# A change to a kernel

A Trainium2 kernel in Tile. Each change is traced through the code before it is run; then its result is given, and at the end why.

## The inputs

From the reference program:

~~~python
D_MODEL = 1024
BATCH = 1
SEQ = 1024
DEPTH = 1
DEC_BATCH = 8
DEC_SEQ = 8
PAST_LEN = 8192
PAGE_SIZE = 128
D_MIX = 2 * D_MODEL
HG_WIDTH = D_MIX // 2
HG_DK = 128
HG_DV = 128
HG_HEADS = HG_WIDTH // HG_DV
HG_CHUNK = 16
M_WIDTH = D_MIX - HG_WIDTH
M_HEADDIM = 64
M_HEADS = M_WIDTH // M_HEADDIM
M_DSTATE = 128
M_GROUPS = 2
M_CONV = 4
M_CHUNK = 128
M_CONV_DIM = M_WIDTH + 2 * M_GROUPS * M_DSTATE
D_FF = 4 * D_MODEL
NORM_EPS = 1e-5
SPLITS = (HG_HEADS * HG_DK, HG_HEADS * HG_DK, HG_WIDTH, HG_WIDTH, M_WIDTH, M_CONV_DIM, M_HEADS)
D_IN_PROJ = sum(SPLITS)
SPLIT_POINTS = tuple(sum(SPLITS[:i + 1]) for i in range(len(SPLITS) - 1))
kernel_name = 'hymba_hgrn2_ssd_decoder_step'
_drawn_inputs = setup_inputs
def setup_inputs(seed: int = 0) -> dict:
    key = jax.random.key(seed)
    ks = jax.random.split(key, 24)
    nrm = jax.random.normal
    dt0 = jnp.exp(jax.random.uniform(ks[10], (DEPTH, M_HEADS), minval=math.log(1e-3), maxval=math.log(1e-1)))
    return {
        'x_prompt': nrm(ks[0], (BATCH, SEQ, D_MODEL), jnp.float32),
        'x_sample': nrm(ks[1], (DEC_BATCH, DEC_SEQ, D_MODEL), jnp.float32),
        'state_hgrn': 0.5 * nrm(ks[2], (DEPTH, DEC_BATCH, HG_HEADS, HG_DK, HG_DV), jnp.float32),
        'state_ssm': 0.3 * nrm(ks[3], (DEPTH, DEC_BATCH, M_HEADS, M_HEADDIM, M_DSTATE), jnp.float32),
        'state_conv': nrm(ks[4], (DEPTH, DEC_BATCH, M_CONV - 1, M_CONV_DIM), jnp.float32),
        'hg_lb_logits': 0.1 * nrm(ks[5], (DEPTH + 1, HG_HEADS * HG_DK), jnp.float32),
        'ln1': 1.0 + 0.02 * nrm(ks[6], (DEPTH, D_MODEL), jnp.float32),
        'w_in': nrm(ks[7], (DEPTH, D_MODEL, D_IN_PROJ), jnp.float32) * D_MODEL ** -0.5,
        'hg_norm': 1.0 + 0.02 * nrm(ks[8], (DEPTH, HG_HEADS, HG_DV), jnp.float32),
        'conv_w': nrm(ks[9], (DEPTH, M_CONV, M_CONV_DIM), jnp.float32) * M_CONV ** -0.5,
        'conv_b': 0.02 * nrm(ks[11], (DEPTH, M_CONV_DIM), jnp.float32),
        'dt_bias': dt0 + jnp.log(-jnp.expm1(-dt0)),
        'a_log': jnp.log(jax.random.uniform(ks[12], (DEPTH, M_HEADS), minval=1.0, maxval=16.0)),
        'd_skip': 1.0 + 0.1 * nrm(ks[13], (DEPTH, M_HEADS), jnp.float32),
        'm_norm': 1.0 + 0.02 * nrm(ks[14], (DEPTH, M_WIDTH), jnp.float32),
        'w_out': nrm(ks[15], (DEPTH, D_MIX, D_MODEL), jnp.float32) * D_MIX ** -0.5,
        'ln2': 1.0 + 0.02 * nrm(ks[16], (DEPTH, D_MODEL), jnp.float32),
        'w_up': nrm(ks[17], (DEPTH, D_MODEL, D_FF), jnp.float32) * D_MODEL ** -0.5,
        'w_down': nrm(ks[18], (DEPTH, D_FF, D_MODEL), jnp.float32) * D_FF ** -0.5,
        'ln_f': 1.0 + 0.02 * nrm(ks[19], (D_MODEL,), jnp.float32),
    }
def setup_inputs(seed=0):
    import zlib
    import numpy as np
    out = dict(_drawn_inputs(seed))
    spreads = {}
    factors = {'hg_norm': 8.0, 'm_norm': 4.87, 'ln2': 3.599, 'ln_f': 2.845}
    for name, (base, spread) in spreads.items():
        noise = np.random.default_rng([zlib.crc32(name.encode()), seed]).standard_normal(out[name].shape)
        drawn = base * np.exp(spread * noise) if base else spread * noise
        out[name] = __import__('jax').numpy.asarray(drawn.astype(out[name].dtype))
    for name, factor in factors.items():
        out[name] = (out[name] * factor).astype(out[name].dtype)
    return out
~~~

## The kernel

This version passes the check below. Parts that the changes do not touch are left out, as marked.

~~~python
from contextlib import ExitStack
import concourse.bass as bass
import concourse.tile as tile
from concourse import mybir
F32 = mybir.dt.float32
F32R = mybir.dt.float32r
U32 = mybir.dt.uint32
AF = mybir.ActivationFunctionType
ALU = mybir.AluOpType
AX = mybir.AxisListType
PSUM = bass.MemoryType.PSUM
DRAM = bass.MemoryType.DRAM
P = 128
D = 1024
KO = D // P
SEQ = 1024
NB = 8
TS = 8
NS = NB * TS
T = SEQ + NS
NC = SEQ // P
NT = NC + 1
DFF = 4096
NH = 8
MH = 16
HD = 64
XBC = 1536
C_Q, C_F, C_I, C_G, C_Z, C_X, C_DT = 0, 1024, 2048, 3072, 4096, 5120, 6656
# ... lines 29 to 43 left out
def bc(ap, axis, n):
    a = ap.unsqueeze(axis)
    shape = list(a.shape)
    shape[axis] = n
    return a.broadcast_to(shape)
class Kernel:
# ... lines 50 to 52 left out
    def nm(self, s):
        self.uid += 1
        return f"{s}_{self.uid}"
# ... lines 56 to 61 left out
    def setup(self):
        nc, a = self.nc, self.a
        nc.scalar.preload_act_table_set("natural_log_exp_and_others")
        cst = self.cst = self.ctx.enter_context(self.tc.tile_pool(name="cst", bufs=1))
        self.dr = self.ctx.enter_context(self.tc.tile_pool(name="dr", bufs=1, space=DRAM))
        self.w = self.ctx.enter_context(self.tc.tile_pool(name="w", bufs=3))
        self.io = self.ctx.enter_context(self.tc.tile_pool(name="io", bufs=4))
        self.ps = self.ctx.enter_context(self.tc.tile_pool(name="ps", bufs=3, space=PSUM))
# ... lines 70 to 77 left out
        self.szd = dr.tile([T, D], F32, name="szd")
# ... lines 79 to 83 left out
        self.xtd = dr.tile([T, D], F32, name="xtd")
        self.bcd = dr.tile([4, P, T], F32, name="bcd")
        self.btd = dr.tile([2, T, P], F32, name="btd")
        self.cumd = dr.tile([P, P], F32, name="cumd")
# ... lines 88 to 96 left out
    def params(self):
        nc, a, cst = self.nc, self.a, self.cst
        if True:
            pp = cst
            rows = pp.tile([100, P], F32, name="prows")
# ... lines 102 to 133 left out
    def rstd(self, pool, ss, n, count, name):
        nc = self.nc
        rows = ss.shape[0]
        ms = pool.tile([rows, n], F32, name=self.nm(name + "m"), tag=name + "m")
        y = pool.tile([rows, n], F32, name=self.nm(name + "y"), tag=name + "y")
        t = pool.tile([rows, n], F32, name=self.nm(name + "t"), tag=name + "t")
        nc.vector.tensor_scalar(out=ms, in0=ss, scalar1=1.0 / count, scalar2=EPS, op0=ALU.mult, op1=ALU.add)
        nc.scalar.activation(y, ms, AF.Ln)
        nc.scalar.activation(y, y, AF.Exp, scale=-0.5)
# ... lines 143 to 147 left out
    def sigmoid_from_exp(self, t):
# ... lines 149 to 151 left out
        nc.scalar.activation(t, t, AF.Exp, scale=-1.0)
# ... lines 153 to 170 left out
    def split(self, hi, lo, x, engine=None):
        nc = self.nc
        nc.scalar.copy(hi, x)
        (engine or nc.vector).tensor_tensor(out=lo, in0=x, in1=hi.bitcast(F32), op=ALU.subtract)
    def mm3(self, ps, sh, sl, mh, ml, start, stop):
        nc = self.nc
        nc.tensor.matmul(ps, sh, mh, start=start, stop=False)
        nc.tensor.matmul(ps, sh, ml, start=False, stop=False)
        return nc.tensor.matmul(ps, sl, mh, start=False, stop=stop)
# ... lines 180 to 183 left out
    def stacked(self, pool, x, n, name):
# ... lines 185 to 187 left out
        nc.vector.tensor_tensor(out=out[NS:P], in0=x[NS:P], in1=out[NS:P].bitcast(F32), op=ALU.subtract)
        return out
    def per_sequence(self, pool, hi, lo, name, tag=None):
# ... lines 191 to 193 left out
        gp.tensor_tensor(out=oh, in0=bc(hi.bitcast(F32), 1, NB), in1=bc(self.seqm, 2, P), op=ALU.mult)
        gp.tensor_tensor(out=ol, in0=bc(lo[0:NS].bitcast(F32), 1, NB), in1=bc(self.seqm[0:NS], 2, P), op=ALU.mult)
# ... lines 196 to 204 left out
    def mm_stacked(self, ps, st, mh, ml):
        self.nc.tensor.matmul(ps, st, mh, start=True, stop=False)
        self.nc.tensor.matmul(ps, st[0:NS], ml, start=False, stop=True)
    def gemm_fm(self, wt, xh, xl, nk, evac, wcol=0, blocks=BLOCKS, tag="mm"):
        cols = slice(wcol, wcol + P)
        for n0, n in blocks:
            ps = self.ps.tile([P, 512], F32, name=self.nm("mm"), tag=tag, bufs=3)
            for k in range(nk):
                hi, lo = wt(k)
                self.mm3(ps[:, :n], hi[:, cols], lo[:, cols], xh(k, n0, n), xl(k, n0, n), k == 0, k == nk - 1)
            evac(ps, n0, n)
    def gemm_fm_k(self, wt, xh, xl, nk, evac, tag, blocks=BLOCKS):
        ps = [self.ps.tile([P, 512], F32, name=self.nm("mk"), tag=tag, bufs=3) for _ in blocks]
        for k in range(nk):
            hi, lo = wt(k)
# ... lines 220 to 227 left out
    def token_tile(self, s0, i):
        nc, a = self.nc, self.a
        rows = P if i < NC else NS
        R = slice(0, rows)
        sl = slice(i * P, i * P + rows)
# ... lines 233 to 235 left out
        nc.scalar.activation(sq[R], x[R], AF.Square, accum_out=ss[R])
        r = self.rstd(s0, ss[R], 1, D, f"r{rows}")
        rb = s0.tile([P, P], F32, name=self.nm("rb"), tag="rb", bufs=2)
        nc.vector.tensor_scalar(out=rb[R], in0=self.ones[R], scalar1=r, scalar2=None, op0=ALU.mult)
        xT = s0.tile([P, KO, P], F32, name=self.nm("xT"), tag="xT", bufs=2)
        for hf in range(2):
            pt = self.ps.tile([P, 4, P], F32, name=self.nm("tp"), tag="tp", bufs=2)
            for j in range(4):
                k = 4 * hf + j
                nc.tensor.transpose(pt[:, j, R], x[R, k * P:(k + 1) * P], self.ident[R, R])
            if hf == 0 or i > 1:
                nc.scalar.copy(xT[:, 4 * hf:4 * hf + 4, R], pt[:, :, R])
            else:
                nc.vector.tensor_copy(xT[:, 4 * hf:4 * hf + 4, R], pt[:, :, R])
        pb = self.ps.tile([P, 512], F32, name=self.nm("pb"), tag="sm", bufs=3)
        nc.tensor.matmul(pb[:, R], rb[R], self.ident[R, R], start=True, stop=True)
        h = s0.tile([P, KO, P], F32, name=self.nm("h"), tag="h", bufs=2)
        for k in range(KO):
            nc.vector.scalar_tensor_tensor(out=h[:, k, R], in0=xT[:, k, R], scalar=self.ln1[:, k:k + 1],
                                           in1=pb[:, R], op0=ALU.mult, op1=ALU.mult)
            nc.scalar.copy(self.hh[k][:, sl], h[:, k, R])
            nc.gpsimd.tensor_tensor(out=self.hl[k][:, sl], in0=h[:, k, R], in1=self.hh[k][:, sl].bitcast(F32),
                                    op=ALU.subtract)
            if i == NC:
                nc.scalar.copy(self.hh[k][:, T:], self.hl[k][:, sl].bitcast(F32))
        for c, s_ in self.places(i):
            nc.sync.dma_start(self.xTd[:, :, c].rearrange("k p t -> p k t"), xT[:, :, s_])
    def places(self, i):
        if i < NC:
            c = i // 4 * TH + i % 4 * P
            return [(slice(c, c + P), slice(0, P))]
        n = NS // 2
        return [(slice(h * TH + SEQ // 2, (h + 1) * TH), slice(h * n, (h + 1) * n)) for h in range(2)]
    def tm_weight(self, cols):
        nc, w = self.nc, self.w
        tot = sum(n for _, n in cols)
        parts = []
        for hf in range(2):
            raw = w.tile([P, 4, tot], F32, name=self.nm("wr"), tag="wr", bufs=2)
            o = 0
            for c0, n in cols:
                nc.sync.dma_start(raw[:, :, o:o + n], self.a["w_in"][0, hf * 512:(hf + 1) * 512, c0:c0 + n]
                                  .rearrange("(k p) c -> p k c", p=P))
# ... lines 279 to 285 stand in the diff
        for k in range(KO):
            hi, lo = wt(k)
            if i < NC:
                self.mm3(ps[:, :tot], self.hh[k][:, sl], self.hl[k][:, sl], hi, lo, k == 0, k == KO - 1)
            else:
# ... lines 291 to 302 stand in the diff
        if j == 0:
            self.token_tile(s0, 0)
        wt = wt or self.tm_weight([(C_I + v0, v1 - v0)])
        for i in range(NT):
            if j == 0 and i > 0:
# ... lines 308 to 333 stand in the diff
            xs = a["x_sample"].rearrange("b t d -> (b t) d")
            self.xin = []
            for i in range(NT):
                x = s0.tile([P, D], F32, name=self.nm("x"), tag="x", bufs=4)
                if i < NC:
# ... lines 339 to 342 left out
                if i == 0:
                    wt = self.tm_weight([(C_DT, MH), (C_I, 260 - MH)])
                    self.first_gain(s0)
                if i == 3:
                    dtb = s0.tile([P, MH], F32, name="dtb", bufs=1)
                    nc.sync.dma_start(dtb, a["dt_bias"][0].partition_broadcast(P))
                    nega = s0.tile([P, MH], F32, name="nega", bufs=1)
# ... lines 350 to 356 stand in the diff
        nc = self.nc
        crow = s0.tile([24, XBC], F32, name="crow", bufs=1)
        nc.sync.dma_start(crow, self.a["state_conv"][0].rearrange("b j c -> (b j) c"))
        pt = self.ps.tile([P, 12, 24], F32, name="phist", tag="tp", bufs=2)
        for f in range(12):
# ... lines 362 to 364 left out
    def dt_math(self, s0, nega):
        nc, cst = self.nc, self.cst
        dt = self.dtt
        m = s0.tile([P, NT, MH], F32, name="dtm", bufs=1)
        e = s0.tile([P, NT, MH], F32, name="dte", bufs=1)
        u = s0.tile([P, NT, MH], F32, name="dtu", bufs=1)
# ... lines 371 to 373 left out
        nc.scalar.activation(e, e, AF.Exp)
        nc.vector.tensor_scalar(out=u, in0=e, scalar1=1.0, scalar2=None, op0=ALU.add)
        nc.vector.tensor_tensor(out=m, in0=m, in1=e, op=ALU.add)
        l = s0.tile([P, NT, MH], F32, name="dtl", bufs=1)
        nc.scalar.activation(l, u, AF.Ln)
        nc.vector.tensor_scalar(out=u, in0=u, scalar1=-1.0, scalar2=None, op0=ALU.add)
        nc.vector.tensor_tensor(out=e, in0=e, in1=u, op=ALU.subtract)
# ... lines 381 to 383 left out
        nc.scalar.activation(nega, nega, AF.Exp)
        la = s0.tile([P, NT, MH], F32, name="la", bufs=1)
        nc.vector.tensor_tensor(out=la, in0=dt, in1=bc(nega, 1, NT), op=ALU.mult)
        nc.vector.tensor_scalar(out=la, in0=la, scalar1=-1.0, scalar2=None, op0=ALU.mult)
        self.tri = cst.tile([P, P], F32, name="tri")
        nc.gpsimd.affine_select(out=self.tri, in_=self.ones, pattern=[[1, P]], compare_op=ALU.is_ge,
                                fill=0.0, base=0, channel_multiplier=-1)
        self.sameb = cst.tile([NS, NB, TS], F32, name="sameb")
        ones3 = self.ones[0:NS, 0:NS].rearrange("p (b t) -> p b t", b=NB)
        nc.gpsimd.affine_select(out=self.sameb, in_=ones3, pattern=[[-TS, NB], [0, TS]],
                                compare_op=ALU.is_ge, fill=0.0, base=0, channel_multiplier=1)
        nc.gpsimd.affine_select(out=self.sameb, in_=self.sameb, pattern=[[TS, NB], [0, TS]],
                                compare_op=ALU.is_ge, fill=0.0, base=TS - 1, channel_multiplier=-1)
        self.trib = cst.tile([NS, NS], F32, name="trib")
        nc.gpsimd.tensor_tensor(out=self.trib, in0=self.sameb.rearrange("p b t -> p (b t)"),
                                in1=self.tri[0:NS, 0:NS], op=ALU.mult)
        sameb = self.sameb.rearrange("p b t -> p (b t)")
        pc = self.ps.tile([P, 512], F32, name="pcum", tag="sm", bufs=3)
        nc.tensor.matmul(pc[:, 0:P], self.tri, la[:, 0:NC, :].rearrange("p c h -> p (c h)"), start=True, stop=True)
        nc.tensor.matmul(pc[0:NS, P:P + MH], self.trib, la[0:NS, NC, :], start=True, stop=True)
        nc.tensor.matmul(pc[:, 256:256 + P], self.ones, la[:, 0:NC, :].rearrange("p c h -> p (c h)"),
                         start=True, stop=True)
        nc.tensor.matmul(pc[0:NS, 256 + P:256 + P + MH], sameb, la[0:NS, NC, :], start=True, stop=True)
        self.cum = cst.tile([P, NT, MH], F32, name="cum")
        self.te = cst.tile([P, NT, MH], F32, name="te")
        self.fs = cst.tile([P, NT, MH], F32, name="fs")
        self.cd = cst.tile([P, NC, MH], F32, name="cd")
        cum, te = self.cum, self.te
        nc.vector.tensor_copy(cum[:, 0:NC, :], pc[:, 0:P].rearrange("p (c h) -> p c h", h=MH))
        nc.vector.tensor_copy(cum[0:NS, NC, :], pc[0:NS, P:P + MH])
        nc.vector.tensor_tensor(out=te[:, 0:NC, :], in0=pc[:, 256:256 + P].rearrange("p (c h) -> p c h", h=MH),
                                in1=cum[:, 0:NC, :], op=ALU.subtract)
        nc.vector.tensor_tensor(out=te[0:NS, NC, :], in0=pc[0:NS, 256 + P:256 + P + MH], in1=cum[0:NS, NC, :],
                                op=ALU.subtract)
        nc.scalar.activation(self.cd, pc[:, 256:256 + P].rearrange("p (c h) -> p c h", h=MH), AF.Exp)
        for sl in ((slice(0, P), slice(0, NC)), (slice(0, NS), slice(NC, NT))):
            nc.scalar.activation(te[sl[0], sl[1], :], te[sl[0], sl[1], :], AF.Exp)
            nc.scalar.activation(self.fs[sl[0], sl[1], :], cum[sl[0], sl[1], :], AF.Exp)
        self.cds = cst.tile([P, MH // 2, NB], F32, name="cds")
# ... lines 423 to 427 left out
        nc.gpsimd.affine_select(out=sm2, in_=ones3, pattern=[[-NS, 2], [-TS, NB]],
                                compare_op=ALU.is_ge, fill=0.0, base=0, channel_multiplier=1)
        nc.gpsimd.affine_select(out=sm2, in_=sm2, pattern=[[NS, 2], [TS, NB]],
                                compare_op=ALU.is_ge, fill=0.0, base=TS - 1, channel_multiplier=-1)
        nc.gpsimd.tensor_tensor(out=self.seqm, in0=sm2[:, 0], in1=sm2[:, 1], op=ALU.add)
        lae = s0.tile([NS, MH, HD], F32, name="lae", bufs=1)
        nc.gpsimd.tensor_copy(lae, bc(la[0:NS, NC, :], 2, HD))
        pd = self.ps.tile([P, 512], F32, name="pcds", tag="sm", bufs=3)
        for hp in range(MH // 2):
            nc.tensor.matmul(pd[:, hp * NB:(hp + 1) * NB], lae[:, 2 * hp:2 * hp + 2, :].rearrange("p h d -> p (h d)"),
                             bm, start=True, stop=True)
        nc.scalar.activation(self.cds, pd[:, 0:MH // 2 * NB].rearrange("p (a b) -> p a b", b=NB), AF.Exp)
        pt = self.ps.tile([P, 512], F32, name="pcumT", tag="tp", bufs=2)
        nc.tensor.transpose(pt[:, 0:P], cum[:, 0:NC, :].rearrange("p c h -> p (c h)"), self.ident)
        nc.tensor.transpose(pt[0:MH, P:P + NS], cum[0:NS, NC, :], self.ident[0:NS, 0:NS])
# ... lines 443 to 448 stand in the diff
        nc, a = self.nc, self.a
        with ExitStack() as es:
            g = self.g = es.enter_context(self.tc.tile_pool(name="sd", bufs=2, reuse_waits="tile"))
# ... lines 452 to 469 stand in the diff
                    nc.tensor.transpose(pt[0:27, j * P:(j + 1) * P], self.cs[:, 4 * q + j, :], self.ident)
                crow = self.c2("ms", [P, 512])
                nc.scalar.copy(crow[0:27, :], pt[0:27, :])
# ... lines 473 to 485 stand in the diff
    def em(self, name, shape):
        return self.g.tile(shape, F32, name=self.nm(name), tag="em", bufs=4)
    def conv_tile(self, f):
        nc, a, g = self.nc, self.a, self.g
        xh, xl = self.hslice()
        wt = self.weight(a["w_in"][0, :, C_X + f * P:C_X + (f + 1) * P], KO, P)
        prev = [None]
        def evac(p_, n0, n):
# ... lines 494 to 511 left out
            nc.scalar.activation(acc[:, 0:w], raw[:, 0:w], AF.Identity, scale=self.cw[:, 0, f:f + 1],
                                 bias=self.cb[:, f:f + 1])
# ... lines 514 to 517 left out
            nc.scalar.activation(e[:, 0:w], acc[:, 0:w], AF.Exp, scale=-1.0)
# ... lines 519 to 526 left out
            if f >= 8:
                nc.sync.dma_start(self.bcd[f - 8][:, n0:n0 + n], act[:, 0:n])
            if f < 10:
                dst = self.xtd[:, f * P:(f + 1) * P] if f < 8 else self.btd[f - 8]
# ... lines 531 to 534 left out
                    nc.tensor.transpose(pt[:, j, :], act[:, j * P:(j + 1) * P], self.ident)
                if q:
                    nc.tensor.transpose(pt[0:q, nch, :], act[:, m:n], self.ident)
                nc.scalar.copy(tok[:, 0:nch], pt[:, 0:nch])
                nc.sync.dma_start(dst[n0:n0 + m, :].rearrange("(c p) d -> p c d", p=P), tok[:, 0:nch])
                if q:
# ... lines 541 to 598 stand in the diff
        for j in range(4):
            nc.tensor.transpose(pt[:, j, :], st[:, j * P:(j + 1) * P], self.ident)
        so = self.c2("ms", [P, 4, P])
        nc.scalar.copy(so, pt)
        nc.sync.dma_start(a["o_smp"][0, 0, 8 * gi:8 * gi + 8].rearrange("(j h) p n -> (h p) j n", h=2), so)
    def ssd_x(self, x, rows, c, h0):
        nc = self.nc
# ... lines 606 to 618 stand in the diff
        nc.scalar.activation(y[r_], y[r_], AF.Copy, scale=r)
        pt = self.ps.tile([P, 4, P], F32, name=self.nm("pyt"), tag="tp", bufs=2)
        for j in range(4):
            nc.tensor.transpose(pt[:, j, 0:rows], y[r_, j * P:(j + 1) * P], self.ident[0:rows, 0:rows])
        ms = self.c2("ms", [P, 4, P])
        nc.vector.tensor_tensor(out=ms[:, :, 0:rows], in0=pt[:, :, 0:rows], in1=bc(self.mn[:, 4 * gi:4 * gi + 4], 2, rows),
                                op=ALU.mult)
        for c, s_ in self.places(col // P):
            nc.sync.dma_start(self.mixd[KO + 4 * gi:KO + 4 * gi + 4, :, c].rearrange("k p t -> p k t"), ms[:, :, s_])
    def ssd_sample(self, gi):
        nc, a, g, ps = self.nc, self.a, self.g, self.ps
        h0 = gi * 8
        R = slice(0, NS)
        bt = g.tile([P, 2, NS], F32, name=self.nm("bcs"), tag="bcs", bufs=1)
        nc.sync.dma_start(bt[:, 0, :], self.bcd[gi][:, SEQ:T])
        nc.sync.dma_start(bt[:, 1, :], self.bcd[2 + gi][:, SEQ:T])
        btok = g.tile([P, P], F32, name=self.nm("bts"), tag="bts", bufs=1)
        for r in (0, NS):
            nc.sync.dma_start(btok[r:r + NS], self.btd[gi][SEQ:T, :])
        bth, btl = self.hilo(g, btok, P, "bt")
        bmh, bml = self.per_sequence(g, bth, btl, "bm", "em")
        pc = ps.tile([P, 512], F32, name=self.nm("pcbs"), tag="sm", bufs=3)
        nc.tensor.matmul(pc[R, 0:NS], bt[:, 0, :], bt[:, 1, :], start=True, stop=True)
        cbs = g.tile([NS, NS], F32, name=self.nm("cbs"), tag="cbs")
        nc.vector.tensor_tensor(out=cbs, in0=pc[R, 0:NS], in1=self.trib, op=ALU.mult)
        em = self.em("ems", [P, 8, P])
        ev = em[R, :, 0:NS]
        nc.sync.dma_start(ev, self.cumsd[h0:h0 + 8, :].partition_broadcast(NS))
        sz = self.c2("sz", [P, 512])
# ... lines 648 to 658 stand in the diff
        nc.vector.tensor_tensor(out=x[R], in0=py[R], in1=x[R], op=ALU.add)
        nc.sync.dma_start(te[NS:P], te[R])
        ted = self.stacked(g, te.rearrange("p h d -> p (h d)"), 512, "ted")
        cts = self.beside(g, bt[:, 1, :], "cts", "bts")
        yf = self.c2("ms", [P, 4, P])
        nc.gpsimd.memset(yf, 0.0)
        for j in range(4):
            hh = h0 + 2 * j
            s0 = self.em("ss0", [P, NB, P])
            nc.sync.dma_start(s0, a["state_ssm"][0, :, hh:hh + 2].rearrange("b h p n -> (h p) b n"))
            for hf in range(2):
                pt = ps.tile([P, 4, P], F32, name=self.nm("pst"), tag="tp", bufs=2)
                for q in range(4):
                    nc.tensor.transpose(pt[:, q, :], s0[:, 4 * hf + q, :], self.ident)
                sth, stl = (g.tile([P, 4, P], F32R, name=self.nm("stb"), tag=t, bufs=2) for t in ("ct", "btok"))
                self.split(sth, stl, pt)
                pi = ps.tile([P, 4, P], F32, name=self.nm("pis"), tag="sm", bufs=3)
                nc.tensor.matmul(pi, cts, sth, start=True, stop=False)
                nc.tensor.matmul(pi, cts, stl, start=False, stop=True)
                self.own_sequence(yf[:, j, :], pi, 4 * hf)
            nc.gpsimd.tensor_tensor(out=s0, in0=s0, in1=bc(self.cds[:, hh // 2, :], 2, P), op=ALU.mult)
            for hf in range(2):
                pd = ps.tile([P, 4, P], F32, name=self.nm("pds"), tag="sm", bufs=3)
                self.mm_stacked(pd, ted[:, j * P:(j + 1) * P], bmh[:, 4 * hf:4 * hf + 4, :],
                                bml[:, 4 * hf:4 * hf + 4, :])
# ... lines 684 to 689 stand in the diff
        nc.vector.tensor_tensor(out=yi[R], in0=yv[R], in1=yi[R], op=ALU.add)
        nc.vector.tensor_tensor(out=yi[R], in0=yi[R], in1=bc(self.fs[R, NC, h0:h0 + 8], 2, HD), op=ALU.mult)
        nc.gpsimd.tensor_tensor(out=x[R], in0=x[R], in1=yi[R], op=ALU.add)
        self.ssd_out(gi, x.rearrange("p h d -> p (h d)"), sz, NS, SEQ)
    def hslice(self):
        return (lambda k, n0, n: self.hh[k][:, n0:n0 + n]), (lambda k, n0, n: self.hl[k][:, n0:n0 + n])
    def hgrn(self, hs):
        nc, a = self.nc, self.a
        with ExitStack() as es:
# ... lines 699 to 705 left out
            nc.gpsimd.affine_select(out=m3, in_=self.tri.rearrange("p (b t) -> p b t", b=4),
                                    pattern=[[32, 4], [0, 32]], compare_op=ALU.is_ge, fill=0.0, base=31,
                                    channel_multiplier=-1)
            nc.gpsimd.affine_select(out=m3, in_=m3, pattern=[[-32, 4], [0, 32]], compare_op=ALU.is_ge, fill=0.0,
# ... lines 710 to 737 left out
    def hgrn_head(self, h):
        nc, a, g, ps = self.nc, self.a, self.g, self.ps
# ... lines 740 to 748 left out
        s0 = g.tile([P, NB, P], F32, name=self.nm("s0"), tag="s0")
        nc.sync.dma_start(s0, a["state_hgrn"][0, :, h].rearrange("b k v -> k b v"))
        A = wk("sig")
        wt = self.weight(a["w_in"][0, :, C_F + h * P:C_F + (h + 1) * P], KO, P)
        self.gemm_fm(wt, xh, xl, KO,
                     lambda p_, n0, n: nc.scalar.activation(A[:, n0:n0 + n], p_[:, :n], AF.Exp, scale=-1.0))
# ... lines 755 to 760 stand in the diff
        C = wk("cum")
        C32 = C[:, 0:SEQ].rearrange("p (b t) -> p b t", t=32)
        C8 = C[:, SEQ:T].rearrange("p (b t) -> p b t", t=TS)
        for n0, n in ((0, 512), (512, 512 + NS)):
            nc.vector.tensor_tensor_scan(out=C[:, n0:n0 + n], data0=self.scanm[:, 0:n], data1=LF[:, n0:n0 + n],
                                         initial=0.0, op0=ALU.mult, op1=ALU.add)
        fac = self.facs[h % 2]
        tot = C[:, 0:SEQ].rearrange("p (c b t) -> p c b t", b=4, t=32)[:, :, :, 31]
# ... lines 769 to 771 left out
        gp.tensor_copy(fr[:, :, 9:12:2], tot[:, :, 1:3])
        gp.tensor_copy(fr[:, :, 2], tot[:, :, 3])
        gp.tensor_tensor(out=fr[:, :, 1], in0=tot[:, :, 2], in1=tot[:, :, 3], op=ALU.add)
        gp.tensor_tensor(out=fr[:, :, 0], in0=tot[:, :, 1], in1=fr[:, :, 1], op=ALU.add)
        gp.tensor_copy(fr[:, :, 5], tot[:, :, 0])
        gp.tensor_tensor(out=fr[:, :, 6], in0=tot[:, :, 0], in1=tot[:, :, 1], op=ALU.add)
        gp.tensor_tensor(out=fr[:, :, 7], in0=fr[:, :, 6], in1=tot[:, :, 2], op=ALU.add)
        gp.tensor_tensor(out=fr[:, :, 8], in0=fr[:, :, 7], in1=tot[:, :, 3], op=ALU.add)
        nc.scalar.activation(fac, fr, AF.Exp)
        decs = g.tile([P, NB], F32, name=self.nm("decs"), tag="decs")
        nc.scalar.activation(decs, C8[:, :, TS - 1], AF.Exp)
        E1 = wk("e1")
        nc.vector.tensor_tensor(out=E1[:, 0:SEQ].rearrange("p (b t) -> p b t", t=32),
                                in0=bc(C32[:, :, 31], 2, 32), in1=C32, op=ALU.subtract)
        nc.vector.tensor_tensor(out=E1[:, SEQ:T].rearrange("p (b t) -> p b t", t=TS),
                                in0=bc(C8[:, :, TS - 1], 2, TS), in1=C8, op=ALU.subtract)
        nc.scalar.activation(E1, E1, AF.Exp)
        KEB = E1
        nc.vector.tensor_tensor(out=KEB, in0=K, in1=E1, op=ALU.mult)
        ke2 = g.tile([P, 2, NS], F32, name=self.nm("ke2"), tag="ke2", bufs=1)
        nc.gpsimd.tensor_copy(ke2, bc(KEB[:, SEQ:T], 1, 2))
        KE = wk("ke")
        nc.vector.tensor_tensor(out=KE[:, 0:SEQ].rearrange("p (c b t) -> p c b t", b=4, t=32),
                                in0=KEB[:, 0:SEQ].rearrange("p (c b t) -> p c b t", b=4, t=32),
                                in1=bc(fac[:, :, 0:4], 3, 32), op=ALU.mult)
# ... lines 797 to 802 stand in the diff
        nc.gpsimd.tensor_copy(Dm[:, SEQ:T], C[:, SEQ:T])
        Q = wk("q")
        wt = self.weight(a["w_in"][0, :, C_Q + h * P:C_Q + (h + 1) * P], KO, P)
        self.gemm_fm(wt, xh, xl, KO, lambda p_, n0, n: nc.scalar.copy(Q[:, n0:n0 + n], p_[:, :n]))
        KD = wk("kd")
        nc.scalar.activation(KD, Dm, AF.Exp, scale=-1.0)
        nc.vector.tensor_tensor(out=KD, in0=K, in1=KD, op=ALU.mult)
        nc.scalar.activation(Dm, Dm, AF.Exp)
        EQ = wk("eq")
        nc.scalar.activation(EQ, C, AF.Exp)
# ... lines 813 to 815 left out
        nc.gpsimd.tensor_tensor(out=QI[:, 0:SEQ].rearrange("p (c b t) -> p c b t", b=4, t=32),
                                in0=EQ[:, 0:SEQ].rearrange("p (c b t) -> p c b t", b=4, t=32),
                                in1=bc(fac[:, :, 4:8], 3, 32), op=ALU.mult)
        Q128 = g.tile([P, NC, 2, 32], F32, name=self.nm("q128"), tag="q128", bufs=1)
        nc.vector.tensor_tensor(out=Q128, in0=EQ[:, 0:SEQ].rearrange("p (c b t) -> p c b t", b=4, t=32)[:, :, 2:4],
                                in1=bc(fac[:, :, 10:12], 3, 32), op=ALU.mult)
# ... lines 822 to 828 left out
        wt = self.weight(a["w_in"][0, :, C_G + h * P:C_G + (h + 1) * P], KO, P)
        if h < NH - 1:
            self.gemm_fm(wt, xh, xl, KO, lambda p_, n0, n: nc.scalar.copy(G[:, n0:n0 + n], p_[:, :n]))
        else:
            self.gemm_fm_k(wt, xh, xl, KO, lambda p_, n0, n: nc.scalar.copy(G[:, n0:n0 + n], p_[:, :n]), "mm")
        SG = wk("sg")
        nc.scalar.activation(SG, G, AF.Exp, scale=-1.0)
        self.sigmoid_from_exp(SG)
        nc.vector.tensor_tensor(out=SG, in0=G, in1=SG, op=ALU.mult)
        pa = ps.tile([P, 512], F32, name=self.nm("pas"), tag="sm", bufs=3)
# ... lines 839 to 844 left out
        pd = ps.tile([P, 4, P], F32, name=self.nm("pds"), tag="sm", bufs=3)
        for j, c in enumerate(cs):
            nc.tensor.matmul(pd[:, j, :], KET0[:, j, :], vt[:, c, :], start=True, stop=True)
        for j, c in enumerate(cs):
            if c == 0:
                nc.vector.tensor_copy(S[:, 0, :], pd[:, 0, :])
            else:
                nc.vector.scalar_tensor_tensor(out=S[:, c, :], in0=S[:, c - 1, :], scalar=fac[:, c, 8:9],
                                               in1=pd[:, j, :], op0=ALU.mult, op1=ALU.add)
# ... lines 854 to 860 left out
        pa = ps.tile([P, 4, P], F32, name=self.nm("pa"), tag="sm", bufs=3)
# ... lines 862 to 864 left out
        pl = ps.tile([P, 2, 4, 64], F32, name=self.nm("pl"), tag="sm", bufs=3)
# ... lines 866 to 874 left out
        nc.vector.copy_predicated(at0, bc(self.m32.bitcast(U32), 1, 4), pa)
# ... lines 876 to 879 left out
        po = ps.tile([P, 4, P], F32, name=self.nm("po"), tag="sm", bufs=3)
# ... lines 881 to 890 left out
        pd = ps.tile([P, 4, P], F32, name=self.nm("pds"), tag="sm", bufs=3)
        for j, c in enumerate(cs):
            nc.tensor.matmul(pd[:, j, :], KET1[:, j, :], vt[:, c, :], start=True, stop=True)
        for j, c in enumerate(cs):
            if c == 0:
                nc.vector.tensor_copy(S[:, 0, :], pd[:, 0, :])
            else:
                nc.vector.scalar_tensor_tensor(out=S[:, c, :], in0=S[:, c - 1, :], scalar=fac[:, c, 8:9],
                                               in1=pd[:, j, :], op0=ALU.mult, op1=ALU.add)
        cs = range(4, 8)
        pa = ps.tile([P, 4, P], F32, name=self.nm("pa"), tag="sm", bufs=3)
# ... lines 902 to 904 left out
        pl = ps.tile([P, 2, 4, 64], F32, name=self.nm("pl"), tag="sm", bufs=3)
# ... lines 906 to 914 left out
        nc.vector.copy_predicated(at1, bc(self.m32.bitcast(U32), 1, 4), pa)
# ... lines 916 to 919 left out
        po = ps.tile([P, 4, P], F32, name=self.nm("po"), tag="sm", bufs=3)
# ... lines 921 to 937 left out
        for hf in range(2):
            sh = g.tile([P, T], F32R, name=self.nm("sh"), tag="wk", bufs=10)[:, 0:D].rearrange("p (b v) -> p b v", v=P)
            self.split(sh[:, 0:4], sh[:, 4:8], s0[:, 4 * hf:4 * hf + 4], nc.gpsimd)
            po = ps.tile([P, 4, P], F32, name=self.nm("posf"), tag="sm", bufs=3)
# ... lines 942 to 950 left out
        for hf in range(2):
            pd = ps.tile([P, 4, P], F32, name=self.nm("pdss"), tag="sm", bufs=3)
# ... lines 953 to 975 left out
    def outproj(self):
        nc, a, ps = self.nc, self.a, self.ps
# ... lines 978 to 984 left out
        for half in (1, 0):
            for t in (0, 1):
                mix = self.mix.pop((half, t))
                for i, d in enumerate((0, 4, 1, 5, 2, 6, 3, 7)):
                    wt = self.weight(a["w_out"][0, half * D:(half + 1) * D, d * P:(d + 1) * P], KO, P)
# ... lines 990 to 995 left out
                        rs[n0] = self.io.tile([P, 384], F32, name=self.nm("res"), tag="res")
# ... lines 997 to 1054 left out
        nc, ps = self.nc, self.ps
# ... lines 1056 to 1110 left out
        for _ in range((0, 0, 0, 2, 2, 1, 1)[i]):
# ... lines 1112 to 1155 left out
        for _ in range(2):
# ... lines 1157 to 1281 left out
        for hf in range(2):
# ... lines 1283 to 1286 left out
    def final_tile(self, acc, us, side, wts, lnf, i):
        nc, a, ps, fin = self.nc, self.a, self.ps, self.fin
        rows = P if i < NC else NS
        R_ = slice(0, rows)
        half, sl = i // 4, slice(i % 4 * P, i % 4 * P + P)
# ... lines 1292 to 1294 left out
        for hf in range(2):
# ... lines 1296 to 1327 left out
        for hf in range(2):
# ... lines 1329 to 1367 left out
~~~

## The check

Each version is built for the chip and then run in the instruction-level simulator with its race detector on. The run must end, and the outputs must be finite and agree with the reference within bounds. A version can fail by a data race, a semaphore race, a deadlock, NaN or inf, wrong values, a read of memory that it has not written, or a refusal by the build. The simulator fills memory that was never written with NaN and refuses most reads of bytes that still belong to an earlier tile. Tile gives a tile its slot at its first write; tiles of one tag take their slots in the order in which the code first writes them, while other ready work may be reordered; a deadlock over slots is found when the kernel is built. The race detector takes semaphore waits and drains, with what follows from them, as order. Queue order serves between TensorE's matmuls and transposes, except in the row-tile case below; on another engine it does not order a compute instruction's write after an earlier compute instruction's read, whatever the distance. It also counts as data races, when nothing orders them, two engines on one PSUM bank and 32-partition quadrant, reads included; two matmuls from different row tiles of one tiling mode into one bank and quadrant; and two Pool instructions in which different Q7 cores both read or both write the same 16 partitions, the cores being counted from each operand's start partition. A wait on an engine's compute instruction covers its earlier compute instructions. Most reads of SBUF or PSUM bytes last written under another tensor's name are refused, padding included.

## Change 1, to the kernel above

~~~diff
--- before.py
+++ after.py
@@ -279,7 +279,9 @@
                 o += n
             parts.append(self.units(raw, 4, tot, 2))
         return lambda k: parts[k // 4](k % 4)
-    def tm_gemm(self, wt, i, tot, pool):
+    def stage(self):
+        return self.io.tile([P, 384], F32, name=self.nm("st"), tag="res")
+    def tm_gemm(self, wt, i, tot):
         nc = self.nc
         ps = self.ps.tile([P, 512], F32, name=self.nm("mm"), tag="mm", bufs=3)
         sl = slice(i * P, (i + 1) * P)
@@ -291,12 +293,12 @@
                 nc.tensor.matmul(ps[:, :tot], self.hh[k][:, sl], hi, start=k == 0, stop=False)
                 nc.tensor.matmul(ps[:, :tot], self.hh[k][:, sl], lo, start=False, stop=k == KO - 1)
         if i == NC:
-            t = pool.tile([P, 260], F32, name=self.nm("st"), tag="st", bufs=3)[0:NS, :tot]
+            t = self.stage()[0:NS, :tot]
             nc.vector.tensor_copy(t, ps[NS:P, :tot])
             nc.vector.tensor_tensor(out=t, in0=ps[0:NS, :tot], in1=t, op=ALU.add)
             return t
         return ps
-    def v_chunk(self, pool, j, s0=None, dtb=None, wt=None):
+    def v_chunk(self, j, s0=None, dtb=None, wt=None):
         nc = self.nc
         o = MH if j == 0 else 0
         v0, v1 = 260 * j - MH + o, 260 * (j + 1) - MH
@@ -308,26 +310,35 @@
                 self.token_tile(s0, i)
             if j == 0 and i == 3:
                 self.params()
-            ps = self.tm_gemm(wt, i, 260, pool)
+            ps = self.tm_gemm(wt, i, 260)
             rows = P if i < NC else NS
-            st = pool.tile([P, 260], F32, name=self.nm("st"), tag="st", bufs=3)
+            st = self.stage()
             nc.scalar.copy(st[0:rows, o:260], ps[0:rows, o:260])
             nc.sync.dma_start(self.vd[i * P:i * P + rows, v0:v1], st[0:rows, o:260])
             if j == 0:
                 nc.vector.tensor_tensor(out=self.dtt[0:rows, i, :], in0=ps[0:rows, 0:MH], in1=dtb[0:rows],
                                         op=ALU.add)
-    def z_chunk(self, pool, j):
+            yield
+    def fill(self, n):
+        while n and self.filler:
+            try:
+                next(self.filler[0])
+                n -= 1
+            except StopIteration:
+                self.filler.pop(0)
+    def z_chunk(self, j):
         nc = self.nc
         wt = self.tm_weight([(C_Z + 256 * j, 256)])
         for i in range(NT):
-            ps = self.tm_gemm(wt, i, 256, pool)
+            ps = self.tm_gemm(wt, i, 256)
             rows = P if i < NC else NS
             R = slice(0, rows)
-            st = pool.tile([P, 260], F32, name=self.nm("sz"), tag="st", bufs=3)
+            st = self.stage()
             nc.scalar.activation(st[R, 0:256], ps[R, 0:256], AF.Exp, scale=-1.0)
             self.sigmoid_from_exp(st[R, 0:256])
             nc.vector.tensor_tensor(out=st[R, 0:256], in0=ps[R, 0:256], in1=st[R, 0:256], op=ALU.mult)
             nc.sync.dma_start(self.szd[i * P:i * P + rows, 256 * j:256 * (j + 1)], st[R, 0:256])
+            yield
     def stage01(self):
         nc, a, cst = self.nc, self.a, self.cst
         with self.tc.tile_pool(name="s0", bufs=2) as s0:
@@ -350,7 +361,8 @@
                     nc.sync.dma_start(nega, a["a_log"][0].partition_broadcast(P))
             self.dtt = cst.tile([P, NT, MH], F32, name="dtt")
             nc.gpsimd.memset(self.dtt[:, NC, :], 0.0)
-            self.v_chunk(s0, 0, s0, dtb, wt)
+            for _ in self.v_chunk(0, s0, dtb, wt):
+                pass
             self.dt_math(s0, nega)
             self.conv_history(s0)
     def conv_history(self, s0):
@@ -443,6 +455,9 @@
         ct = s0.tile([P, P + NS], F32, name="cumT", bufs=1)
         nc.vector.tensor_copy(ct[:, 0:P], pt[:, 0:P])
         nc.vector.tensor_copy(ct[0:MH, P:P + NS], pt[0:MH, P:P + NS])
+        self.ncum = cum
+        nc.vector.tensor_scalar(out=cum[:, 0:NC, :], in0=cum[:, 0:NC, :], scalar1=-1.0, scalar2=None, op0=ALU.mult)
+        nc.vector.tensor_scalar(out=cum[0:NS, NC, :], in0=cum[0:NS, NC, :], scalar1=-1.0, scalar2=None, op0=ALU.mult)
         nc.sync.dma_start(self.cumd, ct[:, 0:P])
         nc.sync.dma_start(self.cumsd, ct[0:MH, P:P + NS])
     def ssd(self):
@@ -452,18 +467,18 @@
             self.dsk = g.tile([P, MH], F32, name="dsk", bufs=1)
             nc.sync.dma_start(self.dsk, a["d_skip"][0].partition_broadcast(P))
             self.cs = g.tile([P, 12, 27], F32, name="cs", bufs=1)
+            self.filler = []
             for f in (10, 8, 0, 1, 2, 3):
                 self.conv_tile(f)
-            self.z_chunk(g, 0)
-            self.z_chunk(g, 1)
-            st = self.ssd_half(0, 0, None)
-            st = self.ssd_half(0, 1, st)
-            self.ssd_sample(0)
-            self.z_chunk(g, 2)
-            self.z_chunk(g, 3)
-            self.ssd_final(0, st)
+            for j in range(2):
+                for _ in self.z_chunk(j):
+                    pass
+            self.filler = [self.z_chunk(2), self.z_chunk(3)]
+            self.ssd_group(0)
+            self.fill(18)
             for f in (11, 9, 4, 5, 6, 7):
                 self.conv_tile(f)
+            self.filler = [self.v_chunk(1), self.v_chunk(2)]
             for q in range(3):
                 pt = self.ps.tile([P, 512], F32, name=self.nm("pcs"), tag="tp", bufs=2)
                 for j in range(4):
@@ -473,13 +488,10 @@
                 cols = slice(q * 512, (q + 1) * 512)
                 nc.sync.dma_start(a["o_cvp"][0, 0, :, cols], crow[0:3, :])
                 nc.sync.dma_start(a["o_cvs"][0, :, :, cols].rearrange("b j c -> (b j) c"), crow[3:27, :])
-            self.ssd_sample(1)
-            st = self.ssd_half(1, 0, None)
-            st = self.ssd_half(1, 1, st)
-            self.ssd_final(1, st)
-            self.v_chunk(g, 1)
-            self.v_chunk(g, 2)
-            self.v_chunk(g, 3)
+                self.fill(1)
+            self.ssd_group(1)
+            self.fill(18)
+            self.filler = [self.v_chunk(3)]
     C2 = {"sz": 3, "x": 3, "xdt": 3, "te": 2, "st": 3, "ms": 2}
     def c2(self, name, shape):
         return self.g.tile(shape, F32, name=self.nm(name), tag="c2" + name, bufs=self.C2[name])
@@ -541,58 +553,88 @@
                     nc.scalar.copy(tok[0:q, nch], pt[0:q, nch])
                     nc.sync.dma_start(dst[SEQ:T, :], tok[0:q, nch, :])
         self.gemm_fm(wt, xh, xl, KO, evac)
-    def ssd_half(self, gi, hf, st):
+    def ssd_group(self, gi):
+        self.ch = {}
+        st = None
+        self.ssd_pre(gi, 0)
+        self.ssd_mid(gi, 0)
+        for c in range(NC):
+            if c + 1 < NC:
+                self.ssd_pre(gi, c + 1)
+            self.fill(1)
+            st = self.ssd_prod(gi, c, st)
+            if c + 1 < NC:
+                self.ssd_mid(gi, c + 1)
+            self.fill(1)
+            if c:
+                self.ssd_end(gi, c - 1)
+            if c == 3:
+                self.ssd_sample(gi)
+        self.ssd_final(gi, st)
+        self.ssd_end(gi, NC - 1)
+    def ssd_pre(self, gi, c):
         nc, a, g, ps = self.nc, self.a, self.g, self.ps
-        h0 = gi * 8
-        sl = slice(hf * 512, (hf + 1) * 512)
-        bt, ct, btok, cbm = (g.tile([P, 4, P], F32, name=self.nm(t), tag=t, bufs=b)
-                             for t, b in (("bt", 1), ("ct", 2), ("btok", 2), ("cbm", 1)))
-        nc.sync.dma_start(bt, self.bcd[gi][:, sl].rearrange("p (c t) -> p c t", c=4))
-        nc.sync.dma_start(ct, self.bcd[2 + gi][:, sl].rearrange("p (c t) -> p c t", c=4))
-        nc.sync.dma_start(btok, self.btd[gi][sl, :].rearrange("(c p) n -> p c n", p=P))
-        pc = ps.tile([P, 4, P], F32, name=self.nm("pcb"), tag="sm", bufs=3)
-        for j in range(4):
-            nc.tensor.matmul(pc[:, j, :], bt[:, j, :], ct[:, j, :], start=True, stop=True)
-        nc.vector.tensor_tensor(out=cbm, in0=pc, in1=bc(self.tri, 1, 4), op=ALU.mult)
-        for j in range(4):
-            c = 4 * hf + j
-            rows = slice(c * P, (c + 1) * P)
-            em = self.em("em", [P, 8, P])
-            nc.sync.dma_start(em, self.cumd[c * MH + h0:c * MH + h0 + 8, :].partition_broadcast(P))
-            sz = self.c2("sz", [P, 512])
-            nc.sync.dma_start(sz, self.szd[rows, gi * 512:(gi + 1) * 512])
-            x = self.c2("x", [P, 8, HD])
-            nc.sync.dma_start(x.rearrange("p h d -> p (h d)"), self.xtd[rows, gi * 512:(gi + 1) * 512])
-            nc.gpsimd.tensor_tensor(out=em, in0=em, in1=bc(self.cum[:, c, h0:h0 + 8], 2, P), op=ALU.subtract)
-            nc.vector.tensor_scalar(out=em, in0=em, scalar1=0.0, scalar2=None, op0=ALU.min)
-            nc.scalar.activation(em, em, AF.Exp)
-            nc.vector.tensor_tensor(out=em, in0=em, in1=bc(cbm[:, j, :], 1, 8), op=ALU.mult)
-            xdt, te = self.ssd_x(x, P, c, h0)
-            pi = None
-            if c > 0:
-                pi = ps.tile([P, 512], F32, name=self.nm("pyi"), tag="sm", bufs=3)
-                nc.tensor.matmul(pi, ct[:, j, :], st, start=True, stop=True)
-            pd = ps.tile([P, 512], F32, name=self.nm("pdd"), tag="sm", bufs=3)
-            nc.tensor.matmul(pd, btok[:, j, :], te.rearrange("p h d -> p (h d)"), start=True, stop=True)
-            stn = self.c2("st", [P, 512])
-            if c > 0:
-                nc.gpsimd.tensor_tensor(out=stn.rearrange("p (h d) -> p h d", d=HD),
-                                        in0=st.rearrange("p (h d) -> p h d", d=HD),
-                                        in1=bc(self.cd[:, c, h0:h0 + 8], 2, HD), op=ALU.mult)
-                nc.vector.tensor_tensor(out=stn, in0=pd, in1=stn, op=ALU.add)
-            else:
-                nc.vector.tensor_copy(stn, pd)
-            py = ps.tile([P, 8, HD], F32, name=self.nm("py"), tag="sm", bufs=3)
-            for h in range(8):
-                nc.tensor.matmul(py[:, h, :], em[:, h, :], xdt[:, h, :], start=True, stop=True)
-            nc.vector.tensor_tensor(out=x, in0=py, in1=x, op=ALU.add)
-            if c > 0:
-                nc.vector.tensor_tensor(out=xdt, in0=pi.rearrange("p (h d) -> p h d", d=HD),
-                                        in1=bc(self.fs[:, c, h0:h0 + 8], 2, HD), op=ALU.mult)
-                nc.gpsimd.tensor_tensor(out=x, in0=x, in1=xdt, op=ALU.add)
-            st = stn
-            self.ssd_out(gi, x.rearrange("p h d -> p (h d)"), sz, P, c * P)
-        return st
+        h0, j = gi * 8, c % 4
+        if j == 0:
+            sl = slice(c * P, c * P + 512)
+            bt, ct, btok, cbm = (g.tile([P, 4, P], F32, name=self.nm(t), tag=t, bufs=b)
+                                 for t, b in (("bt", 1), ("ct", 2), ("btok", 2), ("cbm", 1)))
+            nc.sync.dma_start(bt, self.bcd[gi][:, sl].rearrange("p (c t) -> p c t", c=4))
+            nc.sync.dma_start(ct, self.bcd[2 + gi][:, sl].rearrange("p (c t) -> p c t", c=4))
+            nc.sync.dma_start(btok, self.btd[gi][sl, :].rearrange("(c p) n -> p c n", p=P))
+            pc = ps.tile([P, 4, P], F32, name=self.nm("pcb"), tag="sm", bufs=3)
+            for q in range(4):
+                nc.tensor.matmul(pc[:, q, :], bt[:, q, :], ct[:, q, :], start=True, stop=True)
+            nc.vector.tensor_tensor(out=cbm, in0=pc, in1=bc(self.tri, 1, 4), op=ALU.mult)
+            self.bc4 = ct, btok, cbm
+        rows = slice(c * P, (c + 1) * P)
+        em = self.em("em", [P, 8, P])
+        nc.sync.dma_start(em, self.cumd[c * MH + h0:c * MH + h0 + 8, :].partition_broadcast(P))
+        x = self.c2("x", [P, 8, HD])
+        nc.sync.dma_start(x.rearrange("p h d -> p (h d)"), self.xtd[rows, gi * 512:(gi + 1) * 512])
+        sz = self.c2("sz", [P, 512])
+        nc.sync.dma_start(sz, self.szd[rows, gi * 512:(gi + 1) * 512])
+        self.ch[c] = [em, x, sz, *self.bc4]
+    def decay(self, em, cbm, rows, c, h0):
+        nc = self.nc
+        for h in range(8):
+            nc.scalar.activation(em[:, h, :], em[:, h, :], AF.Exp, bias=self.ncum[0:rows, c, h0 + h:h0 + h + 1])
+        nc.vector.scalar_tensor_tensor(out=em, in0=em, scalar=1.0, in1=bc(cbm, 1, 8), op0=ALU.min, op1=ALU.mult)
+    def ssd_mid(self, gi, c):
+        em, x, sz, ct, btok, cbm = self.ch[c]
+        self.ch[c] += self.ssd_x(x, P, c, gi * 8)
+        self.decay(em, cbm[:, c % 4, :], P, c, gi * 8)
+    def ssd_prod(self, gi, c, st):
+        nc, ps = self.nc, self.ps
+        h0, j = gi * 8, c % 4
+        em, x, sz, ct, btok, cbm, xdt, te = self.ch[c]
+        pi = None
+        if c > 0:
+            pi = ps.tile([P, 512], F32, name=self.nm("pyi"), tag="sm", bufs=3)
+            nc.tensor.matmul(pi, ct[:, j, :], st, start=True, stop=True)
+        pd = ps.tile([P, 512], F32, name=self.nm("pdd"), tag="sm", bufs=3)
+        nc.tensor.matmul(pd, btok[:, j, :], te.rearrange("p h d -> p (h d)"), start=True, stop=True)
+        stn = self.c2("st", [P, 512])
+        if c > 0:
+            nc.vector.tensor_tensor(out=stn.rearrange("p (h d) -> p h d", d=HD),
+                                    in0=st.rearrange("p (h d) -> p h d", d=HD),
+                                    in1=bc(self.cd[:, c, h0:h0 + 8], 2, HD), op=ALU.mult)
+            nc.vector.tensor_tensor(out=stn, in0=pd, in1=stn, op=ALU.add)
+        else:
+            nc.vector.tensor_copy(stn, pd)
+        py = ps.tile([P, 8, HD], F32, name=self.nm("py"), tag="sm", bufs=3)
+        for h in range(8):
+            nc.tensor.matmul(py[:, h, :], em[:, h, :], xdt[:, h, :], start=True, stop=True)
+        if c > 0:
+            nc.vector.tensor_tensor(out=te, in0=pi.rearrange("p (h d) -> p h d", d=HD),
+                                    in1=bc(self.fs[:, c, h0:h0 + 8], 2, HD), op=ALU.mult)
+        nc.vector.tensor_tensor(out=x, in0=py, in1=x, op=ALU.add)
+        if c > 0:
+            nc.vector.tensor_tensor(out=x, in0=x, in1=te, op=ALU.add)
+        return stn
+    def ssd_end(self, gi, c):
+        em, x, sz = self.ch.pop(c)[:3]
+        self.ssd_out(gi, x.rearrange("p h d -> p (h d)"), sz, P, c * P)
     def ssd_final(self, gi, st):
         nc, a = self.nc, self.a
         pt = self.ps.tile([P, 4, P], F32, name=self.nm("pst"), tag="tp", bufs=2)
@@ -606,13 +648,13 @@
         xdt, te = self.c2("xdt", [P, 8, HD]), self.c2("te", [P, 8, HD])
         r = slice(0, rows)
         nc.vector.tensor_tensor(out=xdt[r], in0=x[r], in1=bc(self.dtt[r, c, h0:h0 + 8], 2, HD), op=ALU.mult)
-        nc.gpsimd.tensor_tensor(out=te[r], in0=xdt[r], in1=bc(self.te[r, c, h0:h0 + 8], 2, HD), op=ALU.mult)
+        nc.vector.tensor_tensor(out=te[r], in0=xdt[r], in1=bc(self.te[r, c, h0:h0 + 8], 2, HD), op=ALU.mult)
         nc.vector.tensor_tensor(out=x[r], in0=x[r], in1=bc(self.dsk[r, h0:h0 + 8], 2, HD), op=ALU.mult)
         return xdt, te
     def ssd_out(self, gi, y, sz, rows, col):
         nc, g = self.nc, self.g
         r_ = slice(0, rows)
-        nc.gpsimd.tensor_tensor(out=y[r_], in0=y[r_], in1=sz[r_], op=ALU.mult)
+        nc.vector.tensor_tensor(out=y[r_], in0=y[r_], in1=sz[r_], op=ALU.mult)
         ss = g.tile([P, 1], F32, name=self.nm("yss"), tag="yss")
         nc.scalar.activation(sz[r_], y[r_], AF.Square, accum_out=ss[r_])
         r = self.rstd(g, ss[r_], 1, 512, f"yr{rows}")
@@ -648,11 +690,9 @@
         nc.sync.dma_start(sz[R], self.szd[SEQ:T, gi * 512:(gi + 1) * 512])
         x = self.c2("x", [P, 8, HD])
         nc.sync.dma_start(x[R].rearrange("p h d -> p (h d)"), self.xtd[SEQ:T, gi * 512:(gi + 1) * 512])
-        nc.gpsimd.tensor_tensor(out=ev, in0=ev, in1=bc(self.cum[R, NC, h0:h0 + 8], 2, NS), op=ALU.subtract)
-        nc.vector.tensor_scalar(out=ev, in0=ev, scalar1=0.0, scalar2=None, op0=ALU.min)
-        nc.scalar.activation(ev, ev, AF.Exp)
-        nc.vector.tensor_tensor(out=ev, in0=ev, in1=bc(cbs, 1, 8), op=ALU.mult)
+        self.decay(ev, cbs, NS, NC, h0)
         xdt, te = self.ssd_x(x, NS, NC, h0)
+        self.fill(1)
         py = ps.tile([P, 8, HD], F32, name=self.nm("pys"), tag="sm", bufs=3)
         for h in range(8):
             nc.tensor.matmul(py[R, h, :], ev[:, h, :], xdt[R, h, :], start=True, stop=True)
@@ -684,6 +724,7 @@
                 nc.vector.tensor_tensor(out=s0[:, 4 * hf:4 * hf + 4, :], in0=pd, in1=s0[:, 4 * hf:4 * hf + 4, :],
                                         op=ALU.add)
             nc.sync.dma_start(a["o_sms"][0, :, hh:hh + 2].rearrange("b h p n -> (h p) b n"), s0)
+            self.fill(1)
         yv = yf.rearrange("p j (h d) -> p (j h) d", d=HD)
         yi = self.c2("xdt", [P, 8, HD])
         nc.vector.tensor_copy(yi[R], yv[NS:P])
@@ -755,6 +796,7 @@
         self.sigmoid_from_exp(A)
         LF = wk("lf")
         nc.scalar.activation(LF, A, AF.Ln, bias=self.lb[:, h:h + 1], scale=self.oml[:, h:h + 1])
+        self.fill(4)
         K = A
         nc.vector.tensor_scalar(out=K, in0=A, scalar1=self.noml[:, h:h + 1], scalar2=self.oml[:, h:h + 1],
                                 op0=ALU.mult, op1=ALU.add)
@@ -797,6 +839,7 @@
         K128 = g.tile([P, NC, 2, 32], F32, name=self.nm("k128"), tag="k128", bufs=1)
         nc.vector.tensor_tensor(out=K128, in0=KEB[:, 0:SEQ].rearrange("p (c b t) -> p c b t", b=4, t=32)[:, :, 0:2],
                                 in1=bc(fac[:, :, 9:11], 3, 32), op=ALU.mult)
+        self.fill(9)
         Dm = wk("dm")
         nc.vector.tensor_tensor(out=Dm[:, 0:SEQ].rearrange("p (b t) -> p b t", t=32),
                                 in0=C32, in1=bc(C32[:, :, 15], 2, 32), op=ALU.subtract)
~~~

### Trace

1. Hunks in order.
- `stage()`: staging tiles move from tag "st" to `self.io` tag "res", [P,384], bufs=4.
- `tm_gemm`, `v_chunk`, `z_chunk`: use `stage()`; the two chunk routines become generators; `fill(n)` advances them.
- `stage01`: drains `v_chunk(0)` at once.
- `dt_math`: `cum` negated in place, aliased as `ncum`.
- `ssd`: z chunks 2,3 and v chunks 1,2 become fillers; v chunk 3 is left for `hgrn`.
- `ssd_group/pre/mid/prod/end`: software pipeline over tags em (4), c2x (3), c2sz (3), c2xdt (3), c2te (2), c2st (3), bt (1), ct (2), btok (2), cbm (1), PSUM "sm" (3).
- `decay`: Exp with bias, then min with 1.0, replacing subtract, min 0, Exp.
- `ssd_x`, `ssd_out`: GpSimd ops move to VectorE.
- `ssd_sample`, `hgrn_head`: `decay` and `fill` calls.

2. `decay`: can the Exp overflow? The old code clamped first: `tensor_scalar(out=em, in0=em, scalar1=0.0, op0=ALU.min)`, then Exp. The new code runs `activation(em[:, h, :], em[:, h, :], AF.Exp, bias=self.ncum[...])` unclamped and clamps afterwards with `scalar=1.0, op0=ALU.min`. Element [s,h,t] is exp(cum[t] − cum[s]). `la` = −dt·A is negative, so cum falls along the chunk, and for t < s the argument is positive: the sum of dt·A over up to 127 tokens.

3. Size of that argument. dt = softplus(projection + dt_bias). The projection has unit variance (normalised h, `w_in` scaled by D^-0.5). With dt0 small, softplus(b+z) ≈ dt0·e^z, mean about 1.65·dt0, somewhat less near dt0=0.1 (about 0.15). fp32 exp overflows above 88.7, so mean dt·A must exceed 88.7/127 ≈ 0.70. With mean dt ≈ 1.55·dt0 this needs dt0·A > 0.45. dt0 is log-uniform over two decades (ln range 4.6), A uniform on 1..16. For a given A the chance is ln(A/4.5)/4.6 when A > 4.5: 0.125 at A=8, 0.21 at A=12, 0.275 at A=16. Averaged over A this is about 0.13 per head. Over 16 heads, the chance that no head overflows is 0.87^16 ≈ 0.11. So `em` holds +inf after the activation for about nine draws in ten.

4. What follows the inf. min(inf, 1.0) = 1.0, times `cbm`, which is `pc` × `tri`, zero at t < s and finite: the result is 0. No inf·0 product forms, since op0 runs before op1. For t ≥ s the value is the same as before. The outputs stay finite and right, but the inf is written into SBUF by ScalarE and read by VectorE on the way. Whether the simulator stops on a non-finite intermediate operand: the Trainium skill does not say; the failure class includes values met on the way. In the sample path the index spans 64 tokens, cum restarts per sequence of 8, and arguments stay far below 88.

5. Negating `cum`. Earlier readers: `te` subtract, `fs` Exp, and the two transposes into `pt`, all traced before the negation, so Tile adds the write-after-read waits. `ct` holds the positive copy that goes to `cumd`. The two printed later uses of `self.cum` are both replaced by `decay`. The sign is right: em = cum[t], bias = −cum[s]. Bias `ncum[0:NS, NC, ...]` covers rows that were written.

6. Slots of c2te (2) and c2x, c2sz (3). Trace order at c=3: pre(4), prod(3), mid(4), end(2), sample. te(3)'s last read is `x = x + te` in prod(3), before mid(4) writes te(4). The sample's te takes the slot of te(3) while te(4) lives: two. For x: at pre(c+1), x(c−1), x(c), x(c+1) live: three. At the sample, end(2) has released x(2); x(3), x(4) and the sample's x make three. pre(5) comes after the sample's `ssd_out`, whose release does not depend on chunk 5. sz follows the same count, so neither tag cycles.

7. Slots of em (4), xdt (3). At the sample em(4) is live until prod(4); em(3) is free. `bmh` (tag "em") and "ems" take two of the other three. `s0` of j=0 takes the slot left; "ems" is released after the `py` matmuls, which need nothing from `s0`. Each next `s0` waits for "ems" or for an earlier output DMA. xdt(4), the sample's xdt and `yi` make three. All of these resolve in trace order.

8. ct, btok (2) and cbm (1). At the sample of c=3, ct and btok of the second half are live. `sth`, `stl` use tags "ct" and "btok" with one free slot each, left by the first half after prod(3); each pair is read by the `pi` matmuls and released before the next. pre(4) rewrites cbm: the old cbm's last read is `decay` in mid(3), traced in iteration c=2, ahead of pre(4). `hilo(g, btok, P, "bt")` has its lines left out; `bt` itself is dead after the `pc` matmuls.

9. `te` reused for the inter-chunk term: its reader, the `pd` matmul, is traced earlier, and Tile orders the overwrite. PSUM "sm" in prod: pi, pd, py are three tiles, each read before the next allocation in trace order. Each instruction takes one PSUM input.

10. Filler counts and DRAM reads. Group 0 offers 16 + 5 fills plus `fill(18)` for 18 steps of z2, z3; `szd` columns 512..1023 are written before group 1 reads them. Group 0 reads columns 0..511, drained beforehand. v1, v2: 18 steps against 3 + 21 + 18. v3 writes columns 764..1023, used by heads 5 to 7; `fill(4)` and `fill(9)` in head 0 cover its 9 steps. The loads of `vd` are left out. `self.io`, `self.w` and `self.ps` outlive the ssd pool, so v3 has open pools.

11. Weights held across yields. A filler's `wt` stays live over nine steps while `hgrn_head` calls `self.weight`. In head 0, v3's units are loaded at `fill(4)` and finished at `fill(9)`, before the Q weight is loaded; no weight call is printed between the two. In `ssd_group` no other weight is loaded. "res": at i = NC two staging tiles live, within four slots. Space shrinks, as tag "st" is gone.

12. Operands. `decay`'s VectorE op has a 3-D `em` and a broadcast `cbm`, both starting at partition 0; the moved VectorE ops likewise start at partition 0.

13. Weighing. No slot cycle, race or unwritten read follows from the printed lines. The one fault found is the unclamped Exp of steps 2 to 4: inf in `em` at the first `ssd_mid` of a group with a fast-decaying head, independent of schedule and likely for this draw. The following min hides it from the outputs, so a pass remains possible if only outputs are tested. The forecast is an inf on the way.

Verdict before the run: it produces NaN or inf (chance of passing: 36 in 100).

### Result

The version produced NaN or inf.

~~~text
NonfiniteError: dt.float32@em_351_2601_set+256:[[1024, 128], [1, 128]]_acted has 2080 nonfinite elements, 12.6953125%
~~~

## Trying a fix

Steps 2 to 4 found it: `decay` clamps after the Exp. The message names an `em` tile; offset 256 with a [1, 128] run fits `em[:, 2, :]`, written by the per-head activation, and 2080 of 16384 elements are nonfinite. The argument must be clamped at 0 before the Exp.

~~~diff
--- before.py
+++ after.py
@@ -599,5 +599,7 @@
         nc = self.nc
         for h in range(8):
-            nc.scalar.activation(em[:, h, :], em[:, h, :], AF.Exp, bias=self.ncum[0:rows, c, h0 + h:h0 + h + 1])
+            nc.vector.tensor_scalar(out=em[:, h, :], in0=em[:, h, :], scalar1=self.ncum[0:rows, c, h0 + h:h0 + h + 1],
+                                    scalar2=0.0, op0=ALU.add, op1=ALU.min)
+        nc.scalar.activation(em, em, AF.Exp)
         nc.vector.scalar_tensor_tensor(out=em, in0=em, scalar=1.0, in1=bc(cbm, 1, 8), op0=ALU.min, op1=ALU.mult)
     def ssd_mid(self, gi, c):
~~~

The add and the min give an argument of at most 0 before the Exp, so no inf is written, in the chunks and in `ssd_sample` alike. The later min with 1.0 is then harmless. No tile or slot is added. The risks are a refusal of a pointer scalar beside an immediate, and a fault in the pipelined chunks or the fillers that the early stop hid. Both look small, so a pass is likely. Chance of passing: 87 in 100.

The patched version passed the check.

The run confirms the forecast: the pointer scalar beside an immediate was accepted, and no second fault showed. The version was not run on a chip. The patch cures the fault, since no argument of the Exp is above 0, in the chunks and in `ssd_sample` alike. It gives up the add inside ScalarE's activation, which becomes eight VectorE instructions per tile; `ncum` and the pipeline stay, and the min with 1.0 now does nothing.

## Why change 1 failed

The rule comes from the message: the simulator refuses a non-finite activation result at once, before `op0=ALU.min` can clamp it. Before the change, `scalar1=0.0, op0=ALU.min` ran ahead of the Exp and kept every argument at or below 0, masked triangle included.

By the code, the min with 1.0 and the zeros of `tri` in `cbm` would have turned these elements into 0, so likely only the checker objects; a chip was not run.

The trace in hindsight. The verdict was right. Step 2 decided it by noting that the clamp moved behind the Exp. Step 3's numbers recount: 88.7/127 ≈ 0.70, 0.13 per head, 0.87^16 ≈ 0.11. The result settles step 4's open doubt: the simulator stops on the intermediate inf.

Step 9 is false in "each read before the next allocation in trace order": `pi` is read into `te` only after the `pd` and `py` matmuls have been traced, so it holds its slot across both; the three slots of tag "sm" are still enough. Step 11 holds in the printed lines: the C_F weight is loaded before `fill(4)`, and `wt = self.weight(a["w_in"][0, :, C_Q + ...` follows `fill(9)`; the lines of `units` are left out. Steps 7, 8 and 10 rested in part on the left-out lines of `per_sequence`, `hilo` and the `vd` loads; the patched version keeps that code and passed.

To carry over. When a change moves a clamp or mask from before an Exp to after it, compute the largest argument over the whole tile, masked triangle included, from the input ranges and compare it with 88.7; the simulator stops on the intermediate inf even when a later min would remove it.
